# Rework of the kernel's two ends: start-up loads, warm-up and memory projections, and the closing rows and final norm of the last block

A Trainium2 kernel in Tile, reviewed for correctness before it was run.

## The reference

~~~python
import math
import jax, jax.numpy as jnp
from jax import lax
import numpy as np
D_MODEL = 1024
BATCH = 1
SEQ = 2048
DEPTH = 1
N_MEM = 256
D_MIX = D_MODEL
RET_WIDTH = D_MIX // 2
RET_HEADS = 4
RET_HEAD_DIM = RET_WIDTH // RET_HEADS
POOL_WIDTH = D_MIX - RET_WIDTH
POOL_WINDOWS = (2, 4, 8, 16)
POOL_GROUP = POOL_WIDTH // len(POOL_WINDOWS)
IN_COLS = 4 * RET_WIDTH + POOL_WIDTH
CHUNK = 128
ROPE_BASE = 10000.0
XA_HEADS = 4
XA_HEAD_DIM = D_MODEL // XA_HEADS
D_FF = ((8 * D_MODEL // 3 + 255) // 256) * 256
CONV_WIDTH = 3
EPS = 1e-6
kernel_name = "hybrid_retention_pool_trunk"
def rmsnorm(x, g):
    x32 = x.astype(jnp.float32)
    y = x32 * lax.rsqrt(jnp.mean(x32 * x32, axis=-1, keepdims=True) + EPS)
    return (y * g.astype(jnp.float32)).astype(x.dtype)
def rope(t, positions):
    dh = t.shape[-1]
    inv_freq = jnp.exp(-math.log(ROPE_BASE) * jnp.arange(0, dh, 2, dtype=jnp.float32) / dh)
    ang = positions.astype(jnp.float32)[..., None] * inv_freq
    cos = jnp.cos(ang)[:, :, None, :].astype(t.dtype)
    sin = jnp.sin(ang)[:, :, None, :].astype(t.dtype)
    t1, t2 = jnp.split(t, 2, axis=-1)
    return jnp.concatenate([t1 * cos - t2 * sin, t2 * cos + t1 * sin], axis=-1)
def retention(q, k, v, positions):
    B, S, _ = q.shape
    H, Dh = RET_HEADS, RET_HEAD_DIM
    dt = q.dtype
    N = S // CHUNK
    q = rope(q.reshape(B, S, H, Dh), positions)
    k = rope(k.reshape(B, S, H, Dh), positions) * (Dh ** -0.5)
    v = v.reshape(B, S, H, Dh)
    def to_chunks(t):
        return t.reshape(B, N, CHUNK, H, Dh).transpose(0, 3, 1, 2, 4)
    qc, kc, vc = to_chunks(q), to_chunks(k), to_chunks(v)
    lg = jnp.log1p(-jnp.exp2(-5.0 - jnp.arange(H, dtype=jnp.float32)))
    idx = jnp.arange(CHUNK, dtype=jnp.float32)
    diff = idx[:, None] - idx[None, :]
    dmat = jnp.where(diff >= 0, jnp.exp(lg[:, None, None] * jnp.maximum(diff, 0.0)), 0.0).astype(dt)
    zeta = jnp.exp(lg[:, None] * (CHUNK - 1 - idx)).astype(dt)
    xi = jnp.exp(lg[:, None] * (idx + 1.0)).astype(dt)
    chunk_decay = jnp.exp(lg * CHUNK).astype(dt)
    scores = jnp.einsum('bhnid,bhnjd->bhnij', qc, kc) * dmat[:, None]
    intra = jnp.einsum('bhnij,bhnjv->bhniv', scores, vc)
    kv = jnp.einsum('bhnjd,bhnjv->nbhdv', kc * zeta[:, None, :, None], vc)
    def step(state, kv_n):
        return state * chunk_decay[None, :, None, None] + kv_n, state
    _, states_before = lax.scan(step, jnp.zeros((B, H, Dh, Dh), dt), kv)
    cross = jnp.einsum('bhnid,nbhdv->bhniv', qc, states_before) * xi[:, None, :, None]
    return (intra + cross).transpose(0, 2, 3, 1, 4).reshape(B, S, H, Dh)
def head_rmsnorm(y, g):
    B, S, H, Dh = y.shape
    y32 = y.astype(jnp.float32)
    y32 = y32 * lax.rsqrt(jnp.mean(y32 * y32, axis=-1, keepdims=True) + EPS)
    return (y32.reshape(B, S, H * Dh) * g.astype(jnp.float32)).astype(y.dtype)
def pool_mixer(u, w, scale):
    B, S, _ = u.shape
    u32 = u.astype(jnp.float32)
    cs = jnp.cumsum(u32, axis=1)
    t1 = jnp.arange(1, S + 1, dtype=jnp.int32)
    groups = []
    for gi, wlen in enumerate(POOL_WINDOWS):
        c = cs[:, :, gi * POOL_GROUP:(gi + 1) * POOL_GROUP]
        lower = jnp.concatenate([jnp.zeros((B, wlen, POOL_GROUP), jnp.float32), c[:, :S - wlen]], axis=1)
        count = jnp.minimum(t1, wlen).astype(jnp.float32)[None, :, None]
        mean = (c - lower) / count
        groups.append(mean - u32[:, :, gi * POOL_GROUP:(gi + 1) * POOL_GROUP])
    pooled = jnp.stack(groups, axis=2).astype(u.dtype)
    out = jnp.einsum('bsgc,gcd->bsgd', pooled, w).reshape(B, S, POOL_WIDTH)
    return out * scale
def cross_attn(h, mem_n, wq, wkv, wo):
    B, S, _ = h.shape
    q = (h @ wq).reshape(B, S, XA_HEADS, XA_HEAD_DIM)
    k, v = jnp.split(mem_n @ wkv, 2, axis=-1)
    k = k.reshape(B, N_MEM, XA_HEADS, XA_HEAD_DIM)
    v = v.reshape(B, N_MEM, XA_HEADS, XA_HEAD_DIM)
    s = jnp.einsum('bshd,bmhd->bhsm', q, k).astype(jnp.float32) * (XA_HEAD_DIM ** -0.5)
    p = jax.nn.softmax(s, axis=-1).astype(v.dtype)
    o = jnp.einsum('bhsm,bmhd->bshd', p, v).reshape(B, S, D_MODEL)
    return o @ wo
def conv_glu_ffn(h, w_up, conv_w, conv_b, w_down):
    a = h @ w_up
    S = a.shape[1]
    a1 = jnp.pad(a, ((0, 0), (1, 0), (0, 0)))[:, :S]
    a2 = jnp.pad(a, ((0, 0), (2, 0), (0, 0)))[:, :S]
    c = conv_w[0] * a2 + conv_w[1] * a1 + conv_w[2] * a + conv_b
    gate, val = jnp.split(c, 2, axis=-1)
    return (jax.nn.silu(gate) * val) @ w_down
def setup_inputs(seed: int = 0) -> dict:
    key = jax.random.key(seed)
    ks = jax.random.split(key, 24)
    def nrm(k, shape, scale):
        return jax.random.normal(k, shape, jnp.float32) * scale
    L = DEPTH
    x = nrm(ks[0], (BATCH, SEQ, D_MODEL), 1.0)
    mem = nrm(ks[1], (BATCH, N_MEM, D_MODEL), 1.0)
    offs = jax.random.randint(ks[2], (BATCH, 1), 0, 1024, dtype=jnp.int32)
    positions = (offs + jnp.arange(SEQ, dtype=jnp.int32)[None, :]).astype(jnp.int32)
    return {
        "x": x,
        "mem": mem,
        "positions": positions,
        "mix_norm_g": 1.0 + nrm(ks[3], (L, D_MODEL), 0.02),
        "w_in": nrm(ks[4], (L, D_MODEL, IN_COLS), D_MODEL ** -0.5),
        "ret_gn_g": 1.0 + nrm(ks[5], (L, RET_WIDTH), 0.02),
        "pool_w": nrm(ks[6], (L, len(POOL_WINDOWS), POOL_GROUP, POOL_GROUP), POOL_GROUP ** -0.5),
        "pool_scale": 0.5 + nrm(ks[7], (L, POOL_WIDTH), 0.1),
        "w_out": nrm(ks[8], (L, D_MIX, D_MODEL), (2.0 * D_MIX) ** -0.5),
        "xa_norm_g": 1.0 + nrm(ks[9], (L, D_MODEL), 0.02),
        "mem_norm_g": 1.0 + nrm(ks[10], (D_MODEL,), 0.02),
        "xa_wq": nrm(ks[11], (L, D_MODEL, D_MODEL), D_MODEL ** -0.5),
        "xa_wkv": nrm(ks[12], (L, D_MODEL, 2 * D_MODEL), D_MODEL ** -0.5),
        "xa_wo": nrm(ks[13], (L, D_MODEL, D_MODEL), (2.0 * D_MODEL) ** -0.5),
        "ffn_norm_g": 1.0 + nrm(ks[14], (L, D_MODEL), 0.02),
        "ffn_w_up": nrm(ks[15], (L, D_MODEL, 2 * D_FF), D_MODEL ** -0.5),
        "ffn_conv_w": nrm(ks[16], (L, CONV_WIDTH, 2 * D_FF), CONV_WIDTH ** -0.5),
        "ffn_conv_b": nrm(ks[17], (L, 2 * D_FF), 0.01),
        "ffn_w_down": nrm(ks[18], (L, D_FF, D_MODEL), (2.0 * D_FF) ** -0.5),
        "final_norm_g": 1.0 + nrm(ks[19], (D_MODEL,), 0.02),
    }
def reference(x, mem, positions, mix_norm_g, w_in, ret_gn_g, pool_w, pool_scale, w_out,
              xa_norm_g, mem_norm_g, xa_wq, xa_wkv, xa_wo, ffn_norm_g, ffn_w_up,
              ffn_conv_w, ffn_conv_b, ffn_w_down, final_norm_g):
    mem_n = rmsnorm(mem, mem_norm_g)
    R = RET_WIDTH
    for l in range(DEPTH):
        h = rmsnorm(x, mix_norm_g[l])
        proj = h @ w_in[l]
        q, k, v, g, u = jnp.split(proj, [R, 2 * R, 3 * R, 4 * R], axis=-1)
        y_ret = jax.nn.silu(g) * head_rmsnorm(retention(q, k, v, positions), ret_gn_g[l])
        y_pool = pool_mixer(u, pool_w[l], pool_scale[l])
        x = x + jnp.concatenate([y_ret, y_pool], axis=-1) @ w_out[l]
        x = x + cross_attn(rmsnorm(x, xa_norm_g[l]), mem_n, xa_wq[l], xa_wkv[l], xa_wo[l])
        x = x + conv_glu_ffn(rmsnorm(x, ffn_norm_g[l]), ffn_w_up[l], ffn_conv_w[l],
                             ffn_conv_b[l], ffn_w_down[l])
    return rmsnorm(x, final_norm_g)
_drawn_inputs = setup_inputs
def setup_inputs(seed=0):
    import zlib
    import numpy as np
    out = dict(_drawn_inputs(seed))
    spreads = {}
    factors = {'mix_norm_g': 4.544,
     'ret_gn_g': 8.0,
     'xa_norm_g': 8.0,
     'mem_norm_g': 8.0,
     'ffn_norm_g': 15.086,
     'ffn_conv_b': 30.091,
     'final_norm_g': 8.057}
    for name, (base, spread) in spreads.items():
        noise = np.random.default_rng([zlib.crc32(name.encode()), seed]).standard_normal(out[name].shape)
        drawn = base * np.exp(spread * noise) if base else spread * noise
        out[name] = __import__('jax').numpy.asarray(drawn.astype(out[name].dtype))
    for name, factor in factors.items():
        out[name] = (out[name] * factor).astype(out[name].dtype)
    return out
~~~

## The kernel before

This version passed the check below.

Parts that the change does not touch are left out, as marked.

~~~python
import math
from contextlib import ExitStack, nullcontext
import concourse.bass as bass
import concourse.tile as tile
from concourse import mybir
from concourse._compat import with_exitstack
F32 = mybir.dt.float32
F32R = mybir.dt.float32r
I32 = mybir.dt.int32
AF = mybir.ActivationFunctionType
ALU = mybir.AluOpType
AX = mybir.AxisListType
P = 128
D = 1024
KT = D // P
SEQ = 2048
NMEM = 256
T = 1024
SUB = 512
NB = SEQ // T
NS = T // SUB
HEADS = 4
DFF = 2816
NF = DFF // P
EPS = 1e-6
TEMPS = 10
TW = 576
EDGE = 16
ROUNDS = ((0, 3), (6, 4), (14, 4))
PAIRS = ((15, 8), (0, 4), (14, 9), (1, 5), (2, 6), (12, 10), (3, 7), (11, 13))
_PI = 314159265358979323846264338327950288419716939937510582097494459
_PI_DEN = 10**62
def _two_pi_parts():
    from fractions import Fraction
    tau = Fraction(2 * _PI, _PI_DEN)
    def parts(v, grid):
        hi = Fraction(round(v * 2**grid), 2**grid)
        mid = Fraction(round((v - hi) * 2**21), 2**21)
# ... lines 39 to 63 left out
class Region:
    def __init__(self, arena, first, n):
        self.arena, self.first, self.n = arena, first, n
        w = arena.width
# ... lines 68 to 70 left out
        self.back = None
    def free(self, first=0, n=None):
        n = self.n if n is None else n
        for j in range(first, first + n):
# ... lines 75 to 98 left out
def trunk(ctx, tc, xT, memT, pos, w_qkgu, w_v, wkv, wqT, wo, wout_r, wout_p, poolT, w_up, w_dn, vecs, consts, outT):
    nc = tc.nc
    pe, act, dve, pool, sp = nc.tensor, nc.scalar, nc.vector, nc.gpsimd, nc.sync
    cp = ctx.enter_context(tc.tile_pool(name="cp", bufs=1))
    smp = ctx.enter_context(tc.tile_pool(name="smp", bufs=9))
    mmp = ctx.enter_context(tc.tile_pool(name="mmp", bufs=5, space=bass.MemoryType.PSUM))
    auxp = ctx.enter_context(tc.tile_pool(name="auxp", bufs=2, space=bass.MemoryType.PSUM))
    onep = ctx.enter_context(tc.tile_pool(name="onep", bufs=1, space=bass.MemoryType.PSUM))
    drp = ctx.enter_context(tc.tile_pool(name="drp", bufs=1, space=bass.MemoryType.DRAM))
    names = iter(range(1 << 20))
    nm = lambda s: f"{s}{next(names)}"
    G = cp.tile([P, 28 * T], F32R, tag="G", name="G")
    X = G[:, : 2 * KT * T].rearrange("p (j t) -> p j t", t=T)
    def new_e(dtype):
        return Arena(cp.tile([P, 4 * T], dtype, tag="E", name=nm("E")), 0, 4, T)
    def new_s(dtype, at):
        return cp.tile([P, T], dtype, tag=f"S{at}", name=nm("S"))
    B = Joined(Arena(G, 16 * T, 12, T), new_e(F32R))
    def new_z(dtype):
        return Arena(cp.tile([P, 8 * T + 4 * EDGE], dtype, tag="Z", name=nm("Z")), 0, 8, T)
    Z = new_z(F32)
    TT = Arena(cp.tile([P, TEMPS * TW], F32, tag="T", name="T"), 0, TEMPS, TW)
    R = cp.tile([P, 3 * T], F32, tag="R", name="R")
    Q = cp.tile([P, 3 * T], F32R, tag="Q", name="Q")
    S = [new_s(F32, j) for j in range(2)]
    raws = Places([(R, j * T) for j in range(3)] + [(r, 0) for r in S], T)
    prs = Places([(Q, j * T) for j in range(3)], T)
    vc = cp.tile([P, vecs.shape[1]], F32, tag="vecs", name="vecs")
    cs_t = cp.tile([P, consts.shape[1]], F32, tag="consts", name="consts")
    sp.dma_start(vc, vecs)
    o = 0
    def vec(n):
        nonlocal o
        o += n
        return vc[:, o - n : o]
    mixg, xag, memg, ffng, fing = (vec(KT) for _ in range(5))
    pscale, gng = vec(4), vec(4)
    cw = [vec(2 * NF) for _ in range(3)]
    cb = vec(2 * NF)
# ... lines 138 to 140 left out
    def cst(n):
        nonlocal o
        o += n
        return cs_t[:, o - n : o]
    ident, one = cst(P), cst(1)
    dmat = [cst(P) for _ in range(HEADS)]
    xi, xi2, zeta = cst(HEADS), cst(HEADS), cst(HEADS)
# ... lines 148 to 150 left out
    Xd = drp.tile([NB, KT, P, T], F32, tag="Xd", name="Xd")
    Yd = drp.tile([KT, P, T], F32, tag="Yd", name="Yd")
    Hd = drp.tile([NB, KT // 2, 7, P, SUB], F32, tag="Hd", name="Hd")
    Gd = drp.tile([NB, NF // 2, 8, P, SUB], F32, tag="Gd", name="Gd")
    Ud = drp.tile([NF, 4, P, SUB], F32, tag="Ud", name="Ud")
    Ad = drp.tile([len(PAIRS), 4, P, SUB], F32, tag="Ad", name="Ad")
    Dd = drp.tile([len(ROUNDS), KT // 2, 4, P, SUB], F32, tag="Dd", name="Dd")
    state = cp.tile([P, HEADS, P], F32, tag="state", name="state")
    halo = cp.tile([P, 2 * NF, 2], F32, tag="halo", name="halo")
    phalo = cp.tile([P, 4, 16], F32, tag="phalo", name="phalo")
    ones = cp.tile([P, P], F32R, tag="ones", name="ones")
    t = TT.take()
    dve.memset(t.f[:, :P], 1.0)
    dve.tensor_copy(ones, t.f[:, :P])
    dve.memset(phalo, 0.0)
    Md = drp.tile([2, KT, P, SUB], F32, tag="Md", name="Md")
    VWd = drp.tile([KT, P, KT, P], F32, tag="VWd", name="VWd")
    rope_d = drp.tile([3, P, SUB], F32, tag="rope_d", name="rope_d")
    WPd = drp.tile([KT, P, 4, P], F32, tag="WPd", name="WPd")
    def mmps():
        return mmp.tile([P, SUB], F32, tag="mm", name=nm("mm"))
    act.activation(t.f[:, P : 2 * P], t.f[:, :P], AF.Identity)
    lead = mmps()
    for _ in range(18):
        pe.matmul(lead[:, :P], t.f[:, :P], t.f[:, :P], start=True, stop=True)
    t.free()
    turns_, both = iter(range(1 << 20)), [True]
    def single():
        return onep.tile([P, SUB], F32, tag="one", name=nm("aux"))
    def aux():
        if both[0] and next(turns_) % 3 == 2:
            return single()
        return auxp.tile([P, SUB], F32, tag="aux", name=nm("aux"))
    def small(n=4):
        t = smp.tile([P, 8], F32, tag="sm", name=nm("sm"))
        return t[:, :n]
    def tt(eng, out, a, b, op):
        return eng.tensor_tensor(out=out, in0=a, in1=b, op=op)
    def ts(eng, out, a, s1, op0, s2=None, op1=None):
        if op1 is None:
            return eng.tensor_scalar(out=out, in0=a, scalar1=s1, scalar2=None, op0=op0)
        return eng.tensor_scalar(out=out, in0=a, scalar1=s1, scalar2=s2, op0=op0, op1=op1)
    def stt(out, a, s, b, op0=ALU.mult, op1=ALU.add):
        return dve.scalar_tensor_tensor(out=out, in0=a, scalar=s, in1=b, op0=op0, op1=op1)
    def bcast(v, n):
        return v.rearrange("p (a o) -> p a o", o=1).to_broadcast([P, v.shape[1], n])
    def split(src, hi, lo, g=None, kept=False):
        if g is None:
            one = act.activation(hi, src, AF.Copy)
            two = tt(dve, lo, src, hi.bitcast(F32), ALU.subtract)
        else:
            one = act.activation(hi, src, AF.Identity, scale=g)
            two = stt(lo, src, g, hi.bitcast(F32), ALU.mult, ALU.subtract)
        if kept:
            tc.keep_in_program_order(one)
        if kept == "both":
            tc.keep_in_program_order(two)
    def passes(ps, lhs, rhs, start, stop, more=False):
        (lh, ll), (rh, rl) = lhs, rhs
        pe.matmul(ps, lh, rh, start=start, stop=False, skip_group_check=more)
        pe.matmul(ps, lh, rl, start=False, stop=False, skip_group_check=more)
        latest[0] = pe.matmul(ps, ll, rh, start=False, stop=stop, skip_group_check=more)
    def new_raw():
        r = raws.take()
        r.free()
# ... lines 216 to 246 left out
    def units(weights, rhs, evacs, order, at):
        ps = [[single() if NS * n + s == 5 else mmps() for s in range(NS)] for n, _ in enumerate(weights)]
        for h in range(2):
            for hs, evac, banks in zip(weights, evacs, ps):
                if callable(hs[h]):
                    hs[h] = hs[h]()
                for s in range(NS):
# ... lines 254 to 260 left out
                    if h == 1:
                        evac(s, banks[s])
    def load_tile(src, room=None):
        raw = new_raw() if room is None else room.f
        fetched[0] = sp.dma_start(raw, src.rearrange("p k n -> p (k n)"))
        return raw
    def stats(sums, more=None):
        cols = [ap[:, t * P : (t + 1) * P] for ap in sums for t in range(ap.shape[1] // P)]
        n = len(cols)
# ... lines 270 to 278 left out
    def spread(y, outs, keep=True, late=False):
        yh = smp.tile([P, 8], F32R, tag="yh", name=nm("yh"), bufs=1)[:, : y.shape[1]]
# ... lines 281 to 300 left out
    def spread_steps(y, outs):
        yh = smp.tile([P, 8], F32R, tag="yh", name=nm("yh"), bufs=1)[:, : y.shape[1]]
# ... lines 303 to 306 left out
        for s in range(len(outs)):
            ds.append(prs.take())
            for i, v in enumerate((yh.bitcast(F32), yl)):
                di = ds[s].r[:, i * SUB : (i + 1) * SUB]
                tt(dve, di.rearrange("p (a b) -> p a b", a=n), ident.rearrange("p (o b) -> p o b", o=1).to_broadcast([P, n, P]), bcast(v[:, s * n : (s + 1) * n], P), ALU.mult)
        for _ in range(4):
            yield
        for out, d in zip(outs, ds):
            ps = aux()
            with tc.issue_after(latest[0].ins):
                for i in range(2):
                    pe.matmul(ps, ones, d.r[:, i * SUB : (i + 1) * SUB], start=i == 0, stop=i == 1)
            d.free()
            act.activation(out, ps, AF.Copy)
    def squares(k, src, s_ap, eng=dve, kept=False, bank=False):
        if k == 0:
            one = act.activation(s_ap, src, AF.Square)
        elif bank:
            q = auxp.tile([P, SUB], F32, tag="aux", name=nm("aux"))
            one = act.activation(q, src, AF.Square)
            tt(eng, s_ap, s_ap, q, ALU.add)
        else:
            q = TT.take()
            m = src.shape[-1]
            one = act.activation(q.f[:, :m], src, AF.Square)
            tt(eng, s_ap, s_ap, q.f[:, :m], ALU.add)
            q.free()
        if kept:
            tc.keep_in_program_order(one)
    def folded_weights():
        mp = B.take(4)
        mh = mp.r[:, : 2 * T].rearrange("p (k m) -> p k m", m=NMEM)
        ml = mp.r[:, 2 * T :].rearrange("p (k m) -> p k m", m=NMEM)
        raws, first, bank = [], [], []
        for h in range(2):
            raws.append(Z.take())
            sp.dma_start(raws[h].f.rearrange("p (k m) -> p k m", m=NMEM), memT.rearrange("(k p) m -> p k m", p=P)[:, 4 * h : 4 * h + 4])
            first.append(load_tile(wkv[h]))
        sp.dma_start(cs_t, consts)
        parts = []
        for k in range(KT):
            h, j = divmod(k, 4)
            split(raws[h].f[:, j * NMEM : (j + 1) * NMEM], mh[:, k], ml[:, k], memg[:, k : k + 1])
            if k in (1, 3):
                parts.append(new_pair())
                split(first[0][:, k // 3 * SUB : (k // 3 + 1) * SUB], parts[-1][:, 0], parts[-1][:, 1], kept=k == 1)
        first[0] = parts
        rm = TT.take()
        rn = smp.tile([P, 4], F32, tag="rnm", name="rnm", bufs=1)[:, :2]
        def memory_norm():
            for r in raws:
                act.activation(r.f, r.f, AF.Square)
            f, other = (r.f for r in raws)
            tt(dve, f, f, other, ALU.add)
            for w in (SUB, NMEM):
                tt(dve, f[:, :w], f[:, :w], f[:, w : 2 * w], ALU.add)
            dve.tensor_copy(rn, stats([f[:, :NMEM]]))
            for r in raws:
                r.free()
            spread(rn, [rm.f[:, :NMEM]])
        def project(n):
            if n < 2:
                hs = first[0] if n == 0 else pairs(first[1])
            else:
                hs = pairs(load_tile(wkv[n]))
            if n % 2 == 0 or n >= KT:
                bank[:] = [mmps()]
            at = 0 if n >= KT else n % 2 * NMEM
            ps = bank[0][:, at : at + NMEM]
            for k in range(KT):
                w = [hs[k // 4][:, i, (k % 4) * P : (k % 4 + 1) * P] for i in range(2)]
                passes(ps, w, (mh[:, k], ml[:, k]), k == 0, k == KT - 1)
            return ps
        def row_pairs(src):
            raw = new_raw()
            sp.dma_start(raw, src)
            u = B.take(2)
            for i in range(2):
                split(raw[:, i * SUB : (i + 1) * SUB], u.r[:, i * SUB : (i + 1) * SUB], u.r[:, T + i * SUB : T + (i + 1) * SUB])
            return u
        def keep(dst, t, n):
            act.dma_start(dst, t.f[:, :SUB].rearrange("p (n c) -> p n c", n=n))
            t.free()
        def tiles4(d, nh, k):
            return d[4 * nh : 4 * nh + 4, :, k, :].rearrange("n p c -> p n c")
        kk = B.take(4)
        kp4 = kk.r.rearrange("p (n i m) -> p n i m", i=2, m=NMEM)
        begun = [project(n) for n in range(2)]
        memory_norm()
        for n in range(KT):
            ps = begun[n] if n < 2 else project(n)
            t = TT.take()
            tt(dve, t.f[:, :NMEM], ps, rm.f[:, :NMEM], ALU.mult)
            split(t.f[:, :NMEM], kp4[:, n, 0], kp4[:, n, 1])
            t.free()
            if n == KT - 1:
                rm.free()
            yield
        vv = B.take(4)
        vp4 = vv.r.rearrange("p (n i m) -> p n i m", i=2, m=NMEM)
        for n in range(KT):
            ps = project(KT + n)
            split(ps, vp4[:, n, 0], vp4[:, n, 1])
            if n == KT - 1:
                mp.free()
            yield
        for h in range(HEADS):
            dp = [row_pairs(wqT[(2 * h + dt) * P : (2 * h + dt + 1) * P, :]) for dt in range(2)]
            for k2 in range(KT // 2):
                ps = mmps()
                for j in range(2):
                    for dt in range(2):
                        k = 2 * k2 + j
                        w = [dp[dt].r[:, i * T + k * P : i * T + (k + 1) * P] for i in range(2)]
                        passes(ps[:, j * NMEM : (j + 1) * NMEM], w, (kp4[:, 2 * h + dt, 0], kp4[:, 2 * h + dt, 1]), dt == 0, dt == 1)
                t = TT.take()
                for j in range(2):
                    k = 2 * k2 + j
                    act.activation(t.f[:, j * NMEM : (j + 1) * NMEM], ps[:, j * NMEM : (j + 1) * NMEM], AF.Identity, scale=xag[:, k : k + 1])
                keep(Md[h // 2, 2 * k2 : 2 * k2 + 2, :, (h % 2) * NMEM : (h % 2 + 1) * NMEM].rearrange("k p m -> p k m"), t, 2)
            for u in dp:
                u.free()
# ... lines 429 to 431 left out
        for h in range(HEADS):
            dp = [row_pairs(wo[(2 * h + dt) * P : (2 * h + dt + 1) * P, :]) for dt in range(2)]
            for mt in range(2):
                for nh in range(2):
                    ps = mmps()
                    for dt in range(2):
                        lh = [vp4[:, 2 * h + dt, i, mt * P : (mt + 1) * P] for i in range(2)]
                        w = [dp[dt].r[:, i * T + nh * SUB : i * T + (nh + 1) * SUB] for i in range(2)]
                        passes(ps, lh, w, dt == 0, dt == 1)
# ... lines 441 to 585 left out
    def value_weights(kp, room=None):
# ... lines 587 to 594 left out
        return u
    def values(rn, wp, step=lambda: None, v=None):
        v = v or Z.take(4)
        v4 = v.f.rearrange("p (h c d) -> p h c d", h=HEADS, c=KT)
# ... lines 599 to 641 left out
    def retention(b, h, qkg, v, out):
        q, k, *gs = qkg
        st = state[:, h]
        def col(ap, c):
            return ap[:, c * P : (c + 1) * P]
        def four(ap):
            return ap.rearrange("p (c i) -> p c i", c=4)
        class Half:
# ... lines 650 to 678 left out
            def values(self):
# ... lines 680 to 697 left out
                tt(dve, four(self.kn.f[:, :SUB]), four(y), bcast(rr, P), ALU.mult)
            def scaled(self, rr):
                for c in range(4):
                    act.activation(col(self.kn.f, c), col(self.y, c), AF.Identity, scale=rr[:, 4 * self.s + c : 4 * self.s + c + 1])
# ... lines 702 to 768 left out
    def attention(sums, beside, pace):
        scl, nscl = (smp.tile([P, 8], F32, tag="scl", name=nm("scl"), bufs=2) for _ in range(2))
# ... lines 771 to 838 left out
    def weight_sums():
        jobs = [((w_qkgu[a], w_qkgu[c]), 0, 4, Ad[p]) for p, (a, c) in enumerate(PAIRS)]
        jobs += [((w_up[f], w_up[f + NF]), 0, 4, Ud[f]) for f in range(NF)]
        for at, (k0, n) in enumerate(ROUNDS):
            jobs += [((w_dn[2 * j], w_dn[2 * j + 1]), k0, n, Dd[at, j]) for j in range(KT // 2)]
        def sums(w, k0, n, to):
            a11, a12, a21, a22 = (block(w, i // 2, i % 2, k0, n) for i in range(4))
            d = [to[i][:, : n * P] for i in range(4)]
# ... lines 847 to 869 left out
    class Round:
        def __init__(self, src, n, groups):
            self.src, self.n, self.groups = src, n, groups
    def right(i, j, h):
        at = (4 * i + j) * T + h * SUB
        return G[:, at : at + SUB]
    def low(x, hi, lo, how):
# ... lines 877 to 880 left out
        tt(dve, lo, x, hi.bitcast(F32), ALU.subtract)
    def combining(rd, i, j, kept=False):
        r = TT.take()
        x = r.f[:, :SUB]
# ... lines 885 to 897 left out
    def sums_of(b11, b12, b21, b22, t):
# ... lines 899 to 903 left out
        yield
    def send(to, aps):
        for i, a in aps.items():
            sp.dma_start(to[i], a)
# ... lines 908 to 915 left out
    class Member:
        def __init__(self, w, sums, k0, halves):
            self.n = halves
            part = lambda g, h: block(w, g, h, k0, halves)
# ... lines 920 to 944 left out
    class Up(Member):
        def __init__(self, b, f):
            super().__init__((w_up[f], w_up[f + NF]), Ud[f], 0, 4)
            self.b, self.f, self.how = b, f, ("", "copy", "", "", "copy", "", "")
            self.c = {}
        def bank(self, i, spare):
            return gathered(self, i, spare)
        def place(self):
# ... lines 953 to 968 left out
        def conv(self, g):
# ... lines 970 to 983 left out
            def three():
                c = self.c[g].f
                stt(c, a[:, :T], cw[0][:, f : f + 1], c)
                src.free()
            def four():
                act.activation(self.c[0].f, self.c[0].f, AF.Silu)
            def five():
# ... lines 991 to 1002 left out
                def pair():
# ... lines 1004 to 1007 left out
                    b11, b12, t = (r.f[:, :SUB] for r in x)
                    sp.dma_start(b12, to[7])
                    sp.dma_start(b11, to[0])
                    todo = sums_of(b11, b12, one, two, t)
                    def keep():
                        send(to, {4: t, 1: b12, 2: b11, 6: one})
                        for r in (*x, c):
                            r.free()
                    after(2, lambda: next(todo))
                    after(3, lambda: next(todo))
                    after(5, keep)
                after(2, store)
            return [one, two, three] + ([five] if g else [four])
    class Down(Member):
        def __init__(self, b, j, at, k0, halves):
            super().__init__((w_dn[2 * j], w_dn[2 * j + 1]), Dd[at, j], k0, halves)
            self.b, self.j, self.at, self.how = b, j, at, ("copy", "copy", "", "copy", "copy", "", "")
        def bank(self, i, spare):
            return gathered(self, i, spare)
        def residual(self, q):
            t = TT.take()
            d = Y[self.j].f[:, q * SUB : (q + 1) * SUB]
            s = half(self.b, q)
            sp.dma_start(t.f[:, :SUB], Xd[self.b, 2 * self.j + q // 2][:, s * SUB : (s + 1) * SUB])
            def add():
                tt(dve, d, d, t.f[:, :SUB], ALU.add)
                t.free()
                self.took += 1
            after(2, add)
        def evac(self, i, ps):
            four = Y[self.j].f.rearrange("p (q n) -> p q n", n=SUB)
            q = (0, 3, 1, 0, 3, 1, 2)[i]
            if self.at == 0 and i in (0, 1, 2, 6):
                act.activation(four[:, q], ps, AF.Copy, scale=-1.0 if q > 1 else 1.0)
            else:
                tt(dve, four[:, q], four[:, q], ps, ALU.subtract if q > 1 else ALU.add)
            if i == 0 and self.at == 1:
                took[self.j] = self
                self.took = 0
                for r in range(4):
                    later.append((1, lambda r=r: self.residual(r)))
            if self.at < 2 or i < 3:
                return
            assert took[self.j].took == 4
            def out(q, last=False):
                if not sums:
                    sums.extend([None] * NS)
                n, s = 2 * self.j + q // 2, half(self.b, q)
                v = four[:, q]
                if sums[s] is None:
                    sums[s] = TT.take()
                    act.activation(sums[s].f[:, :SUB], v, AF.Square)
                else:
                    t = TT.take()
                    act.activation(t.f[:, :SUB], v, AF.Square)
                    if last:
                        sums.append(t)
                    else:
                        tt(dve, sums[s].f[:, :SUB], sums[s].f[:, :SUB], t.f[:, :SUB], ALU.add)
                        t.free()
                act.activation(v, v, AF.Identity, scale=fing[:, n : n + 1])
                if self.b + 1 < NB:
                    after(2, lambda: sp.dma_start(Yd[n][:, s * SUB : (s + 1) * SUB], v))
            if self.j == KT // 2 - 1 and i == (6 if self.b < NB - 1 else 4):
                while pending:
                    pending.pop(0)()
                out(q)
                self.norm()
            elif self.j == KT // 2 - 1 and i == 6:
                while pending:
                    pending.pop(0)()
                out(q, True)
                first = firsts[0]
                first.scaled(range(1, 6))
                second = Ending(self.b, 1)
                second.factors()
                second.diagonals()
                second.spread()
                second.scaled(range(KT))
            else:
                pending.append(lambda: out(q))
        def norm(self):
            rb = []
            if self.b == NB - 1:
                firsts.append(Ending(self.b, 0))
                after(1, firsts[0].factors)
                after(2, firsts[0].diagonals)
                after(3, firsts[0].spread)
                after(3, lambda: firsts[0].scaled(range(6, KT), range(6, KT)))
                after(3, lambda: pending.append(lambda: firsts[0].scaled(range(1))))
                return
            done = list(sums)
            sums.clear()
            steps = norm_steps(done, rb)
            def step():
                if next(steps, True) is None:
                    after(1, step)
                else:
                    for n in range(KT):
                        for s in range(NS):
                            later.append((1, lambda n=n, s=s: last_norm(0, n, s, rb)))
            after(2, step)
    def half(b, q):
        return q % 2 if b < NB - 1 else 1 - q % 2
    class Ending:
        def __init__(self, b, s):
            self.b, self.s = b, s
        def factors(self):
            rest = sums.pop() if self.s else None
            self.y = stats([sums[self.s].f[:, :SUB]], None if rest is None else rest.f[:, :SUB])
        def diagonals(self):
            n = SUB // P
            yh = smp.tile([P, 8], F32R, tag="yh", name=nm("yh"), bufs=1)[:, :n]
            yl = small(n)
            dve.tensor_copy(yh, self.y)
            tt(dve, yl, self.y, yh.bitcast(F32), ALU.subtract)
            self.d = prs.take()
            for i, v in enumerate((yh.bitcast(F32), yl)):
                di = self.d.r[:, i * SUB : (i + 1) * SUB]
                tt(dve, di.rearrange("p (a b) -> p a b", a=n), ident.rearrange("p (o b) -> p o b", o=1).to_broadcast([P, n, P]), bcast(v, P), ALU.mult)
        def spread(self):
            self.ps = aux()
            for i in range(2):
                pe.matmul(self.ps, ones, self.d.r[:, i * SUB : (i + 1) * SUB], start=i == 0, stop=i == 1)
            self.d.free()
            if not self.s:
                self.rb = TT.take()
                act.activation(self.rb.f[:, :SUB], self.ps, AF.Copy)
        def scaled(self, ns, pooled=()):
            at = self.b * T + self.s * SUB
            for n in ns:
                c = (n % 2) * T + (1 - self.s) * SUB
                v = Y[n // 2].f[:, c : c + SUB]
                if n in pooled:
                    tt(pool, v, v, self.rb.f[:, :SUB], ALU.mult)
                else:
                    tt(dve, v, v, self.ps, ALU.mult)
                (act if self.s and n % 2 else sp).dma_start(outT[n * P : (n + 1) * P, at : at + SUB], v)
    def wide_norm(y, halves, rb):
        yh = smp.tile([P, 8], F32R, tag="yh", name=nm("yh"), bufs=1)[:, : y.shape[1]]
        yl = small(y.shape[1])
        dve.tensor_copy(yh, y)
        tt(dve, yl, y, yh.bitcast(F32), ALU.subtract)
        n = SUB // P
        for s in halves:
            d = prs.take()
            for i, v in enumerate((yh.bitcast(F32), yl)):
                di = d.r[:, i * SUB : (i + 1) * SUB]
                tt(dve, di.rearrange("p (a b) -> p a b", a=n), ident.rearrange("p (o b) -> p o b", o=1).to_broadcast([P, n, P]), bcast(v[:, s * n : (s + 1) * n], P), ALU.mult)
            ps = aux()
            for i in range(2):
                pe.matmul(ps, ones, d.r[:, i * SUB : (i + 1) * SUB], start=i == 0, stop=i == 1)
            d.free()
            rb.append(TT.take())
            act.activation(rb[s].f[:, :SUB], ps, AF.Copy)
            yield ps
    def norm_steps(done, rb):
        y = stats([r.f[:, :SUB] for r in done])
        for r in done:
            r.free()
# ... lines 1168 to 1170 left out
    def last_norm(b, n, s, rb):
        t = TT.take()
        v = t.f[:, :SUB]
        def scale():
            tt(dve, v, v, rb[s].f[:, :SUB], ALU.mult)
            if n == KT - 1:
                rb[s].free()
            after(2, store)
        def store():
            sp.dma_start(outT[n * P : (n + 1) * P, b * T + s * SUB : b * T + (s + 1) * SUB], v)
            t.free()
        sp.dma_start(v, Yd[n][:, s * SUB : (s + 1) * SUB])
        after(2, scale)
    halves = {}
    for k0, n in ROUNDS:
        for j in range(n):
            halves[k0 + j], halves[k0 + n + j] = (k0 // 2 + j, 0), (k0 // 2 + j, 1)
    took = {}
    clock, waiting = [0], []
    def after(n, f):
        waiting.append((clock[0] + n, f))
    def until_room(places, n):
        for _ in range(99):
            if places.room() >= n:
                return
            w = min(waiting, key=lambda w: w[0])
            waiting.remove(w)
            w[1]()
        assert False, "no room"
    pending, later, sums, Y, fetches, firsts = [], [], [], [], [], []
    def rounds():
        out = []
        for b in range(NB):
            ups = [Up(b, f) for f in range(NF)]
            groups = [ups[:2]] + [[u] for u in ups[2:-2]] + [ups[-2:]]
            out.append(Round(lambda i, j, b=b: Hd[b, j, i], 4, groups))
        for b in range(NB):
            for at, (k0, n) in enumerate(ROUNDS):
                ms = [Down(b, j, at, k0, n) for j in range(KT // 2)]
                out.append(Round(lambda i, j, b=b, k0=k0: Gd[b, k0 // 2 + j, i], n, [ms[:2], ms[2:]]))
        return out
    def run(rds):
        items = [(rd, g, m, i) for rd in rds for g in rd.groups for i in ((0, 1, 2, 5, 4, 3, 6) if g is rds[-1].groups[-1] else range(7)) for m in g]
        fetches[:] = [(m, i) for _, _, m, i in items]
        made, highs = [], []
        tiles, due, live = [], [], []
        for p, rd in zip(rds, rds[1:]):
            last = {i: at for at, (r, _, _, i) in enumerate(items) if r is p}
            first = {i: at for at, (r, _, _, i) in reversed(list(enumerate(items))) if r is rd}
            at = 0.0
            for i in range(7):
# ... lines 1222 to 1230 left out
        def lows():
            while highs:
                m, i, hi, lo = highs.pop(0)
                m.low(i, hi, lo)
        def fetch():
            m, i = fetches.pop(0)
            m.fetch(i)
        def fill():
            lows()
            if len(made) < len(items) and prs.room():
                m, i = items[len(made)][2:]
                while i not in m.raw:
                    fetch()
                made.append(prs.take())
                highs.append((m, i, *m.high(i, made[-1])))
            while fetches and raws.room():
                fetch()
        def advance():
            live[:] = [(n, g) for n, g in live if next(g, True) is None]
        def begin():
            rd, i, j, _, first = tiles.pop(0)
            live.append((first, combining(rd, i, j)))
            next(live[-1][1])
        ordered = ExitStack()
        for at, (rd, g, m, i) in enumerate(items):
            clock[0] = at
            if at == len(items) - 5:
                ordered.enter_context(tc.manual_schedule(engines={pe.engine, dve.engine, act.engine}))
            lows()
            while len(made) <= at or highs:
                fill()
            while any(n <= at for n, _ in live) or (tiles and tiles[0][4] <= at):
                if tiles and tiles[0][4] <= at:
                    begin()
                advance()
            ps = m.bank(i, m is not g[0])
            pr = made[at].r.rearrange("p (i n) -> p i n", i=2)
            for j in range(rd.n):
                w = [pr[:, h, j * P : (j + 1) * P] for h in range(2)]
                passes(ps, w, (right(i, j, 0), right(i, j, 1)), j == 0 and i in (0, 1, 3), j == rd.n - 1, i != 3)
            made[at].free()
            due()
            if isinstance(m, Down) and not Y:
                while pending:
                    pending.pop(0)()
                until_room(CC, 4)
                Y.extend(Arena(Z.t, 2 * j * T, 2, T).take(2) for j in range(KT // 2))
            m.evac(i, ps)
            fill()
            for _ in range(2):
                if pending:
                    pending.pop(0)()
            if later and at > 40 and TT.room() >= later[0][0] + (1 if tiles else 0):
                later.pop(0)[1]()
            advance()
            while tiles and tiles[0][3] - 1 <= at and TT.room() >= (4 if isinstance(m, Up) else 2):
                begin()
        while pending or waiting:
            clock[0] += 1
            if pending:
                pending.pop(0)()
            due()
        ordered.close()
        assert not (waiting or later or pending or fetches)
    def fourth(r, j):
        return r.r[:, 2 * j * SUB : (2 * j + 1) * SUB], r.r[:, (2 * j + 1) * SUB : (2 * j + 2) * SUB]
# ... lines 1297 to 1330 left out
    def head_projections(b, v, rb, t1, t2, z, got):
# ... lines 1332 to 1398 left out
        class Heads(Member):
            def __init__(self, p):
                super().__init__([w_qkgu[n] for n in PAIRS[p]], Ad[p], 0, 4)
                self.groups, self.how, self.seen, self.acc = PAIRS[p], [""] * 7, set(), None
                self.ended = []
            def begun(self):
                both_gates = all(n // 4 == 2 for n in self.groups)
                self.acc = []
# ... lines 1407 to 1464 left out
        class Late:
# ... lines 1466 to 1480 left out
            def low(self, i, hi, lo):
                low(self.raw[i].f, hi, lo, "")
                self.raw.pop(i).free()
        def settle(last=False):
            ready.sort(key=lambda r: r[1].arena is not far)
            first = [r for r in ready if r[0] not in (3, 5)]
# ... lines 1487 to 1505 left out
            mix[k] = (u, to)
        def kept(h):
            yield from retention(b, h, (outs[h], outs[4 + h], *gates[h]), v, None)
            ready.append((h, outs[h]))
# ... lines 1510 to 1587 left out
    def rows_norm(s_acc):
        rn = smp.tile([P, 8], F32, tag="rn", name=nm("rn"), bufs=3)
# ... lines 1590 to 1592 left out
        return rn
    def norm_tables(s_acc, wide=True, late=False):
        rn = rows_norm(s_acc)
        rb, last = [], None
# ... lines 1597 to 1599 left out
        return rn, rb, last
    def normed_tiles(b, j, q, rb, kept=False):
        for i, v in enumerate(q):
            n, s = j + 4 * (i // 2), i % 2
# ... lines 1604 to 1672 left out
    for b in range(NB):
# ... lines 1674 to 1759 left out
        Z = new_z(F32)
# ... lines 1761 to 1828 left out
    AA = Places([(Z.t, j * (T + EDGE)) for j in range(4)], T + EDGE)
    CC = Places([(Z.t, 4 * EDGE + j * T) for j in range(4, 8)], T)
# ... lines 1831 to 1858 left out
_INS = ["xT", "memT", "pos", "w_qkgu", "w_v", "wkv", "wqT", "wo", "wout_r", "wout_p", "poolT", "w_up", "w_dn", "vecs", "consts"]
# ... lines 1860 to 1909 left out
def kernel(**inputs):
# ... lines 1911 to 1915 left out
    args = [nc.dram_tensor(n, arrays[n].shape, mybir.dt.from_np(arrays[n].dtype), kind="ExternalInput").ap() for n in _INS]
    args.append(nc.dram_tensor("outT", (D, SEQ), F32, kind="ExternalOutput").ap())
# ... lines 1918 to 1922 left out
~~~

## The change

The start is reordered so that the first loads arrive in halves, fewer warm-up matmuls run, and two memory projections share one PSUM bank before either is evacuated. At the tail, the final norm of the last block no longer uses hi/lo diagonals. It takes column sums, a square root with one Newton step, and an fp32 matmul of the broadcast factor against the identity. The second half's sum of squares is collected in a zeroed PSUM bank, and the work on the first half's outputs is spread between the last products.

~~~diff
--- before.py
+++ after.py
@@ -124,9 +124,9 @@
     raws = Places([(R, j * T) for j in range(3)] + [(r, 0) for r in S], T)
     prs = Places([(Q, j * T) for j in range(3)], T)
     vc = cp.tile([P, vecs.shape[1]], F32, tag="vecs", name="vecs")
     cs_t = cp.tile([P, consts.shape[1]], F32, tag="consts", name="consts")
-    sp.dma_start(vc, vecs)
+    act.dma_start(vc, vecs)
     o = 0
     def vec(n):
         nonlocal o
         o += n
@@ -158,23 +158,18 @@
     state = cp.tile([P, HEADS, P], F32, tag="state", name="state")
     halo = cp.tile([P, 2 * NF, 2], F32, tag="halo", name="halo")
     phalo = cp.tile([P, 4, 16], F32, tag="phalo", name="phalo")
     ones = cp.tile([P, P], F32R, tag="ones", name="ones")
-    t = TT.take()
-    dve.memset(t.f[:, :P], 1.0)
-    dve.tensor_copy(ones, t.f[:, :P])
+    warm = TT.take()
+    dve.memset(warm.f[:, :P], 1.0)
+    dve.tensor_copy(ones, warm.f[:, :P])
     dve.memset(phalo, 0.0)
     Md = drp.tile([2, KT, P, SUB], F32, tag="Md", name="Md")
     VWd = drp.tile([KT, P, KT, P], F32, tag="VWd", name="VWd")
     rope_d = drp.tile([3, P, SUB], F32, tag="rope_d", name="rope_d")
     WPd = drp.tile([KT, P, 4, P], F32, tag="WPd", name="WPd")
     def mmps():
         return mmp.tile([P, SUB], F32, tag="mm", name=nm("mm"))
-    act.activation(t.f[:, P : 2 * P], t.f[:, :P], AF.Identity)
-    lead = mmps()
-    for _ in range(18):
-        pe.matmul(lead[:, :P], t.f[:, :P], t.f[:, :P], start=True, stop=True)
-    t.free()
     turns_, both = iter(range(1 << 20)), [True]
     def single():
         return onep.tile([P, SUB], F32, tag="one", name=nm("aux"))
     def aux():
@@ -336,27 +331,34 @@
     def folded_weights():
         mp = B.take(4)
         mh = mp.r[:, : 2 * T].rearrange("p (k m) -> p k m", m=NMEM)
         ml = mp.r[:, 2 * T :].rearrange("p (k m) -> p k m", m=NMEM)
-        raws, first, bank = [], [], []
-        for h in range(2):
-            raws.append(Z.take())
-            sp.dma_start(raws[h].f.rearrange("p (k m) -> p k m", m=NMEM), memT.rearrange("(k p) m -> p k m", p=P)[:, 4 * h : 4 * h + 4])
-            first.append(load_tile(wkv[h]))
-        sp.dma_start(cs_t, consts)
+        bank = []
+        raws, first = [Z.take() for _ in range(2)], [new_raw()]
+        for q in range(4):
+            to = raws[q // 2].f[:, q % 2 * SUB : (q % 2 + 1) * SUB].rearrange("p (k m) -> p k m", m=NMEM)
+            sp.dma_start(to, memT.rearrange("(k p) m -> p k m", p=P)[:, 2 * q : 2 * q + 2])
+            if q < 2:
+                sp.dma_start(first[0][:, q * SUB : (q + 1) * SUB], wkv[0][:, 4 * q : 4 * q + 4].rearrange("p k n -> p (k n)"))
+        first.append(load_tile(wkv[1]))
+        tc.keep_in_program_order(act.activation(warm.f[:, P : 2 * P], warm.f[:, :P], AF.Identity))
+        lead = mmps()
+        for _ in range(9):
+            pe.matmul(lead[:, :P], warm.f[:, :P], warm.f[:, :P], start=True, stop=True)
+        warm.free()
         parts = []
         for k in range(KT):
             h, j = divmod(k, 4)
-            split(raws[h].f[:, j * NMEM : (j + 1) * NMEM], mh[:, k], ml[:, k], memg[:, k : k + 1])
-            if k in (1, 3):
+            split(raws[h].f[:, j * NMEM : (j + 1) * NMEM], mh[:, k], ml[:, k], memg[:, k : k + 1], kept="both")
+            if k in (0, 3):
                 parts.append(new_pair())
-                split(first[0][:, k // 3 * SUB : (k // 3 + 1) * SUB], parts[-1][:, 0], parts[-1][:, 1], kept=k == 1)
+                split(first[0][:, k // 3 * SUB : (k // 3 + 1) * SUB], parts[-1][:, 0], parts[-1][:, 1], kept="both")
         first[0] = parts
         rm = TT.take()
         rn = smp.tile([P, 4], F32, tag="rnm", name="rnm", bufs=1)[:, :2]
         def memory_norm():
             for r in raws:
-                act.activation(r.f, r.f, AF.Square)
+                tc.keep_in_program_order(act.activation(r.f, r.f, AF.Square))
             f, other = (r.f for r in raws)
             tt(dve, f, f, other, ALU.add)
             for w in (SUB, NMEM):
                 tt(dve, f[:, :w], f[:, :w], f[:, w : 2 * w], ALU.add)
@@ -368,11 +370,11 @@
             if n < 2:
                 hs = first[0] if n == 0 else pairs(first[1])
             else:
                 hs = pairs(load_tile(wkv[n]))
-            if n % 2 == 0 or n >= KT:
+            if n % 2 == 0:
                 bank[:] = [mmps()]
-            at = 0 if n >= KT else n % 2 * NMEM
+            at = n % 2 * NMEM
             ps = bank[0][:, at : at + NMEM]
             for k in range(KT):
                 w = [hs[k // 4][:, i, (k % 4) * P : (k % 4 + 1) * P] for i in range(2)]
                 passes(ps, w, (mh[:, k], ml[:, k]), k == 0, k == KT - 1)
@@ -390,24 +392,30 @@
         def tiles4(d, nh, k):
             return d[4 * nh : 4 * nh + 4, :, k, :].rearrange("n p c -> p n c")
         kk = B.take(4)
         kp4 = kk.r.rearrange("p (n i m) -> p n i m", i=2, m=NMEM)
-        begun = [project(n) for n in range(2)]
+        ps = [project(n) for n in range(2)]
+        sp.dma_start(cs_t, consts)
         memory_norm()
         for n in range(KT):
-            ps = begun[n] if n < 2 else project(n)
-            t = TT.take()
-            tt(dve, t.f[:, :NMEM], ps, rm.f[:, :NMEM], ALU.mult)
-            split(t.f[:, :NMEM], kp4[:, n, 0], kp4[:, n, 1])
-            t.free()
+            if n > 1:
+                ps.append(project(n))
+            if n % 2:
+                for at in (n - 1, n):
+                    t = TT.take()
+                    tt(dve, t.f[:, :NMEM], ps.pop(0), rm.f[:, :NMEM], ALU.mult)
+                    split(t.f[:, :NMEM], kp4[:, at, 0], kp4[:, at, 1])
+                    t.free()
             if n == KT - 1:
                 rm.free()
             yield
         vv = B.take(4)
         vp4 = vv.r.rearrange("p (n i m) -> p n i m", i=2, m=NMEM)
         for n in range(KT):
-            ps = project(KT + n)
-            split(ps, vp4[:, n, 0], vp4[:, n, 1])
+            ps.append(project(KT + n))
+            if n % 2:
+                for at in (n - 1, n):
+                    split(ps.pop(0), vp4[:, at, 0], vp4[:, at, 1])
             if n == KT - 1:
                 mp.free()
             yield
         for h in range(HEADS):
@@ -1036,9 +1044,16 @@
             after(2, add)
         def evac(self, i, ps):
             four = Y[self.j].f.rearrange("p (q n) -> p q n", n=SUB)
             q = (0, 3, 1, 0, 3, 1, 2)[i]
-            if self.at == 0 and i in (0, 1, 2, 6):
+            closing = self.b == NB - 1 and self.at == 2 and (self.j, i) in (LAST, (KT // 2 - 1, 3), (KT // 2 - 2, 6))
+            if closing and i == 3:
+                firsts[0].scaled(range(2))
+            if closing and (self.j, i) == LAST:
+                for c in range(SUB // P):
+                    v = four[:, q, c * P : (c + 1) * P]
+                    tt(dve, v, v, ps[:, c * P : (c + 1) * P], ALU.subtract)
+            elif self.at == 0 and i in (0, 1, 2, 6):
                 act.activation(four[:, q], ps, AF.Copy, scale=-1.0 if q > 1 else 1.0)
             else:
                 tt(dve, four[:, q], four[:, q], ps, ALU.subtract if q > 1 else ALU.add)
             if i == 0 and self.at == 1:
@@ -1048,54 +1063,69 @@
                     later.append((1, lambda r=r: self.residual(r)))
             if self.at < 2 or i < 3:
                 return
             assert took[self.j].took == 4
-            def out(q, last=False):
+            def square(q, n=1):
+                t = TT.take()
+                w = SUB // n
+                for c in range(0, SUB, w):
+                    act.activation(t.f[:, c : c + w], four[:, q, c : c + w], AF.Square)
+                return t
+            def gain(q):
+                n = 2 * self.j + q // 2
+                act.activation(four[:, q], four[:, q], AF.Identity, scale=fing[:, n : n + 1])
+            def out(q):
                 if not sums:
                     sums.extend([None] * NS)
                 n, s = 2 * self.j + q // 2, half(self.b, q)
                 v = four[:, q]
                 if sums[s] is None:
-                    sums[s] = TT.take()
-                    act.activation(sums[s].f[:, :SUB], v, AF.Square)
+                    sums[s] = square(q)
                 else:
-                    t = TT.take()
-                    act.activation(t.f[:, :SUB], v, AF.Square)
-                    if last:
-                        sums.append(t)
-                    else:
-                        tt(dve, sums[s].f[:, :SUB], sums[s].f[:, :SUB], t.f[:, :SUB], ALU.add)
-                        t.free()
-                act.activation(v, v, AF.Identity, scale=fing[:, n : n + 1])
+                    t = square(q)
+                    tt(dve, sums[s].f[:, :SUB], sums[s].f[:, :SUB], t.f[:, :SUB], ALU.add)
+                    t.free()
+                gain(q)
                 if self.b + 1 < NB:
                     after(2, lambda: sp.dma_start(Yd[n][:, s * SUB : (s + 1) * SUB], v))
+            if closing and (self.j, i) == LAST:
+                rest = square(q, 4)
+                gain(q)
+                first, second = firsts[0], Ending(self.b, 1)
+                first.scaled(range(7, KT))
+                second.factors(rest, squared[-1])
+                second.spread()
+                second.scaled(range(1), 4)
+                second.scaled(range(1, KT))
+                return
+            if closing:
+                squared.append((square(q), lambda: gain(q)))
+                if i == 3:
+                    firsts[0].scaled(range(2, 6))
+                    return
+                squared.append(mmps()[:, : SUB // P])
+                dve.memset(squared[-1], 0.0)
+                total = sums[half(self.b, q)].f[:, :SUB]
+                for t, g in squared[:2]:
+                    g()
+                    tt(dve, total, total, t.f[:, :SUB], ALU.add)
+                    t.free()
+                firsts[0].scaled(range(6, 7))
+                return
             if self.j == KT // 2 - 1 and i == (6 if self.b < NB - 1 else 4):
                 while pending:
                     pending.pop(0)()
                 out(q)
                 self.norm()
-            elif self.j == KT // 2 - 1 and i == 6:
-                while pending:
-                    pending.pop(0)()
-                out(q, True)
-                first = firsts[0]
-                first.scaled(range(1, 6))
-                second = Ending(self.b, 1)
-                second.factors()
-                second.diagonals()
-                second.spread()
-                second.scaled(range(KT))
+            elif self.b == NB - 1 and self.j == KT // 2 - 2 and i == 3:
+                firsts[0].factors()
+                pending.append(lambda: out(q))
             else:
                 pending.append(lambda: out(q))
         def norm(self):
             rb = []
             if self.b == NB - 1:
                 firsts.append(Ending(self.b, 0))
-                after(1, firsts[0].factors)
-                after(2, firsts[0].diagonals)
-                after(3, firsts[0].spread)
-                after(3, lambda: firsts[0].scaled(range(6, KT), range(6, KT)))
-                after(3, lambda: pending.append(lambda: firsts[0].scaled(range(1))))
                 return
             done = list(sums)
             sums.clear()
             steps = norm_steps(done, rb)
@@ -1111,38 +1141,39 @@
         return q % 2 if b < NB - 1 else 1 - q % 2
     class Ending:
         def __init__(self, b, s):
             self.b, self.s = b, s
-        def factors(self):
-            rest = sums.pop() if self.s else None
-            self.y = stats([sums[self.s].f[:, :SUB]], None if rest is None else rest.f[:, :SUB])
-        def diagonals(self):
+        def factors(self, rest=None, room=None):
+            parts = [sums[self.s]] + ([rest] if rest else [])
             n = SUB // P
-            yh = smp.tile([P, 8], F32R, tag="yh", name=nm("yh"), bufs=1)[:, :n]
-            yl = small(n)
-            dve.tensor_copy(yh, self.y)
-            tt(dve, yl, self.y, yh.bitcast(F32), ALU.subtract)
-            self.d = prs.take()
-            for i, v in enumerate((yh.bitcast(F32), yl)):
-                di = self.d.r[:, i * SUB : (i + 1) * SUB]
-                tt(dve, di.rearrange("p (a b) -> p a b", a=n), ident.rearrange("p (o b) -> p o b", o=1).to_broadcast([P, n, P]), bcast(v, P), ALU.mult)
+            ps = aux()[:, :n] if room is None else room
+            for i, r in enumerate(parts):
+                for c in range(n):
+                    pe.matmul(ps[:, c : c + 1], r.f[:, c * P : (c + 1) * P], one, start=room is None, stop=i == len(parts) - 1, skip_group_check=room is not None)
+            if self.s:
+                warm = mmps()
+                for _ in range(4):
+                    pe.matmul(warm, ones, right(0, 0, 0), start=True, stop=True)
+            v, y, t = small(n), small(n), small(n)
+            act.activation(t, ps, AF.Sqrt, bias=eps, scale=1.0 / D)
+            ts(dve, v, ps, 1.0 / D, ALU.mult, EPS, ALU.add)
+            dve.reciprocal(y, t)
+            tt(dve, t, y, y, ALU.mult)
+            stt(t, t, -0.5, v, ALU.mult, ALU.mult)
+            stt(y, t, 1.5, y, ALU.add, ALU.mult)
+            self.y = y
         def spread(self):
-            self.ps = aux()
-            for i in range(2):
-                pe.matmul(self.ps, ones, self.d.r[:, i * SUB : (i + 1) * SUB], start=i == 0, stop=i == 1)
-            self.d.free()
-            if not self.s:
-                self.rb = TT.take()
-                act.activation(self.rb.f[:, :SUB], self.ps, AF.Copy)
-        def scaled(self, ns, pooled=()):
+            self.ps = (mmps if self.s else aux)()
+            for c in range(SUB // P):
+                pe.matmul(self.ps[:, c * P : (c + 1) * P], self.y[:, c : c + 1].to_broadcast([P, P]), ident, start=True, stop=True)
+        def scaled(self, ns, parts=1):
             at = self.b * T + self.s * SUB
             for n in ns:
                 c = (n % 2) * T + (1 - self.s) * SUB
                 v = Y[n // 2].f[:, c : c + SUB]
-                if n in pooled:
-                    tt(pool, v, v, self.rb.f[:, :SUB], ALU.mult)
-                else:
-                    tt(dve, v, v, self.ps, ALU.mult)
+                w = SUB // parts
+                for c in range(0, SUB, w):
+                    tt(dve, v[:, c : c + w], v[:, c : c + w], self.ps[:, c : c + w], ALU.mult)
                 (act if self.s and n % 2 else sp).dma_start(outT[n * P : (n + 1) * P, at : at + SUB], v)
     def wide_norm(y, halves, rb):
         yh = smp.tile([P, 8], F32R, tag="yh", name=nm("yh"), bufs=1)[:, : y.shape[1]]
         yl = small(y.shape[1])
@@ -1184,9 +1215,10 @@
     halves = {}
     for k0, n in ROUNDS:
         for j in range(n):
             halves[k0 + j], halves[k0 + n + j] = (k0 // 2 + j, 0), (k0 // 2 + j, 1)
-    took = {}
+    took, squared, eps = {}, [], phalo[:, 0, :1]
+    LAST = (KT // 2 - 1, 6)
     clock, waiting = [0], []
     def after(n, f):
         waiting.append((clock[0] + n, f))
     def until_room(places, n):
@@ -1253,8 +1285,11 @@
             next(live[-1][1])
         ordered = ExitStack()
         for at, (rd, g, m, i) in enumerate(items):
             clock[0] = at
+            if at == len(items) - 24:
+                dve.memset(eps, EPS)
+                tc.keep_in_program_order(act.activation(phalo[:, 0, 1:2], eps, AF.Sqrt))
             if at == len(items) - 5:
                 ordered.enter_context(tc.manual_schedule(engines={pe.engine, dve.engine, act.engine}))
             lows()
             while len(made) <= at or highs:
@@ -1267,8 +1302,10 @@
             pr = made[at].r.rearrange("p (i n) -> p i n", i=2)
             for j in range(rd.n):
                 w = [pr[:, h, j * P : (j + 1) * P] for h in range(2)]
                 passes(ps, w, (right(i, j, 0), right(i, j, 1)), j == 0 and i in (0, 1, 3), j == rd.n - 1, i != 3)
+                if at == len(items) - 3 and j == 1:
+                    firsts[0].spread()
             made[at].free()
             due()
             if isinstance(m, Down) and not Y:
                 while pending:
~~~

## The check

The check is the build for the chip, then a run in the instruction-level simulator with its race detector on. The run must end, and the outputs must be finite and agree with the reference within bounds. The ways it can end:

A. it passes
B. a data race: two accesses to the same memory (SBUF, PSUM or DRAM) that nothing orders, a PSUM bank conflict among them
C. a semaphore race: a wait that different increments can meet, or an increment or clear that is not ordered with a wait and can change what the wait sees
D. deadlock or hang: instructions wait on each other for ever, whether the build finds the cycle, the simulator stops, or the run times out
E. NaN or inf turns up in an output or on the way
F. wrong values: finite, but they differ from the reference by more than the check allows
G. a read of memory that was never written or still holds another tile's data, or an access out of bounds
H. the build refuses the kernel: no space, an operand or instruction that the hardware rules do not allow, or a check of the builder such as low-precision accumulation
I. the chip stops the program with an error

## The review, before the run

**Tail order.** The last group runs `(0, 1, 2, 5, 4, 3, 6)` for j=2,3, so the last five items are (3,4), (2,3), (3,3), (2,6), (3,6). For the last block, `half` maps q1 and q3 to s=0, and q0 and q2 to s=1.
- At (3,4), `pending` is flushed and `out(q)` completes `sums[0]`. `norm` then creates `firsts[0]`.
- (2,3) calls `firsts[0].factors()`, and its own `out` is popped at the end of that item.
- `firsts[0].spread()` runs inside (3,3) at `j == 1`. This round has n=4, so the line is reached.
- `scaled` covers 0–1, 2–5, 6 and 7: eight rows, each once. Each row had its gain applied in `out` beforehand.

**Second half's sum.** `sums[1]` gets j=0 and j=1 (q0, q2) and j=2 q0 through `out`. It gets j=3 q0 and j=2 q2 through `squared[:2]`. `rest` supplies j=3 q2, so all eight tiles are counted once. Each Square is issued on ACT before the in-place `gain`. `lambda: gain(q)` closes over its own `evac` call, so q is not shared.

**Zeroed bank.** `dve.memset(squared[-1], 0.0)` is followed by matmuls with `start=False`. The PSUM page of the Trainium skill says DVE writes do not touch the written bits. A set bit adds to 0 and a clear bit overwrites, so the first part is right either way. The second part then finds the bit set and adds. Only four columns are written and read. The warm-up matmuls use another tile, so no `start` clears these bits in between.

**Spread.** The stationary operand is y[k] in every column and the moving operand is `ident`, so out[m,n] = y[n], in fp32. Four single-matmul groups share a bank. Each start clears bits and leaves data, as the earlier K projections already relied on. The spread lands in the middle of the (3,3) group but in a different bank.

**Newton step.** t = y², then t·(−0.5)·v, then (t+1.5)·y: correct.

**Banks and slots.**
- After the first spread, no new product bank is opened; the (2,6) and (3,6) accumulators already exist.
- The mm tag then gains `squared`, `warm` and the second `ps`, first written in code order, with at most about four live out of five.
- `small` takes three tiles per ending from nine slots.
- Temporaries stay near five.

**`eps` in `phalo`.** The pooling of both blocks precedes these rounds, and the cell is written 24 items before the end. The Sqrt that follows only writes the neighbouring cell.

**ACT and DVE on one bank.** In `factors`, the Sqrt and the `ts` both read `ps` with no data edge between them. In the V loop, ACT may read the second half of a bank while DVE still reads the first. On the chip such reads collide. Tile orders any same-bank pair of two engines within a tile, so this closes, though it rests on the framework.

**Start.**
- Four memory DMAs fill 512 columns each. The two `wkv[0]` halves fill the raw tile that `k in (0, 3)` splits.
- `cs_t` is loaded before `memory_norm`, whose `stats` and `spread` need it. The two projections ahead of it use no constants.
- `warm` in `folded_weights` is the outer region; the one in `factors` is local.

**Projections.** `ps` holds two entries at each odd n and is empty after each loop. KT is even, so the V loop opens a bank at each even n. The second group's start comes after the first group has finished, so its cleared bits do no harm.

**Least trust.** The V loop now holds an mm bank across a `yield`. If the interleaved caller opened five mm banks in that gap, as `units` can, the `prs` reuse could close a slot cycle. The K loop held a bank across the same kind of gap in the passing version, so this is probably safe, but the caller is not shown. Next is the step-0 stationary operand in `to_broadcast([P, P])`: no rule shown forbids it, and the kernel broadcasts other operands with the same call.

Chances: A 80%, B 4%, C 1%, D 4%, E 1%, F 3%, G 2%, H 4%, I 1%.

Forecast: A

## The result

The version passed the check. It also gave the right result on a Trainium2 chip.

## Which parts matter

Each of these was run through the same check:

- the change without its part at lines 340 to 358 (from `raws, first, bank = [], [], []`) of the kernel before: was refused by the build ("AssertionError: no room /   line 252, in units: next(behind[0], None) /   line 746, in retention: c.scores()")

## Why

**Sum of squares for the closing half.** `firsts` and `second` each need eight squared tiles per half.
- For the last block, `half` gives `1 - q % 2`, so q 0 and 2 belong to s=1.
- Five of those tiles reach `sums[1]` through `out`: j=0 and j=1 twice each, and j=2 at q=0.
- `for t, g in squared[:2]` adds j=3 q=0 and j=2 q=2. `rest` carries j=3 q=2. That makes eight, each once.
- `square(q)` is issued before the in-place `gain(q)`, so the gain never enters the statistic. If the tile named `LAST` also went through `out`, it would be counted twice; if `squared` were dropped, two tiles would be missing. Neither slip was run.

**The PSUM bank filled in two parts.** `factors` walks all four columns for `sums[1]` and then all four for `rest`. With `start=True` in the first walk, each column's start would clear the written bits of the whole bank. The second walk would then overwrite the first three columns instead of adding to them. The code avoids this with `dve.memset(squared[-1], 0.0)` and `start=room is None`. The Trainium skill's page on PSUM gives the reason it works: a zero seed is right whether the bits are set or clear. The first half has one part only, so starting every column there is harmless.

**Order at the tail.** With the order `(0, 1, 2, 5, 4, 3, 6)`, the last five items are (3,4), (2,3), (3,3), (2,6), (3,6).
- `firsts` is filled at (3,4), `factors` runs at (2,3), and `spread` runs inside (3,3) at `j == 1`. The first `scaled(range(2))` follows in the evacuation of (3,3).
- From `at == len(items) - 5` on, PE, DVE and ACT keep code order. Each consumer is written after its producer, so no engine waits for data that is produced later in its own queue; waits for slots are a separate matter. Calling `scaled` before `spread` would have failed at build, because `self.ps` would not exist yet (not run).

**Projections sharing a bank.** Each group of eight `passes` finishes before the next group's start in the same bank. The cleared bits therefore belong to a finished sum whose data stays. Both loops evacuate at odd n, and KT is even, so `ps` is empty after each loop.

**The warm-up region.** `warm = TT.take()` and `warm.free()` now sit far apart. The one run with a part left out restores the old start block, which has no `warm.free()`. That leaves one of the ten `TT` places taken for good. The build refused it with "AssertionError: no room", reached from `c.scores()` in `retention`. The other takes in that block keep their frees, so the unfreed `warm` is the likely cause. The message does not name the pool, and the failing take is in lines left out.

**Not settled.** The exact number of mm banks open while the V loop holds one across `yield` depends on lines left out; the passing build shows only that it suffices. No run isolates the tail, the zero seed or the `eps` cell in `phalo`. The step-0 stationary operand `self.y[:, c : c + 1].to_broadcast([P, P])` was accepted and gave right values here.

## On a chip

The check counts a PSUM bank conflict among its data races, and none was reported; the Trainium skill's PSUM page says the hardware does not arbitrate such a collision, so the order between ACT and DVE on one bank has to hold on the chip too. By the same page the zero seed makes the state of the written bits that an earlier kernel left irrelevant for the four columns it covers. The reported chip run gave the right result; whether the new tail is faster was not shown.

## The review in hindsight

The forecast was right. The deciding steps were the count "so all eight tiles are counted once" and the reading of the zeroed bank, "the first part is right either way", followed by the check that no other `start` falls in that bank.

The review had one real gap. It counted temporaries only at the tail ("Temporaries stay near five"). At the start it said only that `warm` "is the outer region". It never paired `warm = TT.take()` with `warm.free()`, although that pair is now split between the set-up code and `folded_weights`. The run with the start block left out was refused with "no room" in `retention`, which suggests how little slack that pool has there. Both lines stand in the diff, so the pairing could have been closed in one line.

The place it trusted least, the bank held across `yield`, was argued by analogy with the K loop and not with a count. The result fits, but the caller was not available to count.

## What to carry to other kernels

When a change moves a take and its free into different functions, pair them by hand and recount the pool at its tightest later user, not only near the edit; a place that is never returned can surface as a refusal far away. When several columns of one PSUM bank, in the same quadrants, are summed in passes that interleave, do not let every column start its own group: check that the columns are disjoint and either are zeroed first and summed with no start, or that only the first matmul issued in that bank × quadrant has a start. When a final reduction is split over several paths, list every tile and check that each enters once and before any in-place scaling.
